# A change to a kernel

A Trainium2 kernel in raw Bass. Each change is traced through the code before it is run; then its result is given, and at the end why.

## The inputs

From the reference program:

~~~python
D_MODEL = 1024
BATCH = 1
SEQ = 256
DEPTH = 1
CHUNK = 64
CONV_A_GROUPS = 8
CONV_A_GROUP_DIM = D_MODEL // 16
CONV_A_DIM = CONV_A_GROUPS * CONV_A_GROUP_DIM
CONV_A_WIDTH = 3
DN_HEADS = 4
DN_HEAD_DIM = D_MODEL // 8
DN_DIM = DN_HEADS * DN_HEAD_DIM
DN_CONV_WIDTH = 4
MIX_DIM = CONV_A_DIM + DN_DIM
IN_PROJ_DIM = 3 * CONV_A_DIM + 4 * DN_DIM + 2 * DN_HEADS
N_GROUPS = 4
EXPERTS_PER_GROUP = 8
N_EXPERTS = N_GROUPS * EXPERTS_PER_GROUP
TOP_K = 2
EXPERT_FF = D_MODEL // 2
MOE_BLOCK = 128
EPS = 1e-6
DEPTH_2 = 2
N_EVEN = (DEPTH_2 + 1) // 2
N_ODD = DEPTH_2 // 2
RET_HEADS = 4
RET_DV = D_MODEL // 2 // RET_HEADS
RET_DK = RET_DV
ROPE_BASE = 10000.0
GLA_HEADS = 4
GLA_DV = D_MODEL // 2 // GLA_HEADS
GLA_DK = GLA_DV // 2
GLA_RANK = 16
GLA_TAU = 16.0
AB_IN = sum(AB_SIZES)
HGRN_DK = 128
HGRN_HEADS = D_MODEL // HGRN_DK
HGRN_DV = D_MODEL // HGRN_HEADS
C_IN = 4 * D_MODEL
D_FF = ((8 * D_MODEL // 3 + 255) // 256) * 256
N_EXPERTS_2 = 8
_drawn_inputs = setup_inputs
def setup_inputs(seed=0):
    out = dict(first_inputs(seed))
    for name, value in second_inputs(seed + 1).items():
        if name != "x":
            out[name + "_2"] = value
    return out
def setup_inputs(seed=0):
    import zlib
    import numpy as np
    out = dict(_drawn_inputs(seed))
    spreads = {}
    factors = {'norm_mix_g_2': 2.91,
     'norm_ffn_g_2': 9.13,
     'final_norm_g_2': 8.076,
     'gla_b_a2_2': 4.074,
     'ret_norm_g_2': 22.853,
     'gla_norm_g_2': 8.0,
     'hgrn_lb_logits_2': 8.0,
     'hgrn_norm_g_2': 30.417}
    for name, (base, spread) in spreads.items():
        noise = np.random.default_rng([zlib.crc32(name.encode()), seed]).standard_normal(out[name].shape)
        drawn = base * np.exp(spread * noise) if base else spread * noise
        out[name] = __import__('jax').numpy.asarray(drawn.astype(out[name].dtype))
    for name, factor in factors.items():
        out[name] = (out[name] * factor).astype(out[name].dtype)
    return out
~~~

## The kernel

This version passes the check below. Parts that the changes do not touch are left out, as marked.

~~~python
from contextlib import ExitStack
import concourse.bass as bass
from concourse import mybir
import numpy as np
F32 = mybir.dt.float32
F32R = mybir.dt.float32r
I32 = mybir.dt.int32
ALU = mybir.AluOpType
ACT = mybir.ActivationFunctionType
AX_X = mybir.AxisListType.X
EXP_LN = "natural_log_exp_and_others"
P = 128
T = 256
NT = T // P
D = 1024
# ... lines 16 to 19 left out
HC = H4 * T
# ... lines 21 to 30 left out
LEVELS = (32, 16, 8, 4, 2, 1)
# ... lines 32 to 35 left out
C_RET = C_LEVEL + len(LEVELS) * P
# ... lines 37 to 61 left out
def constants():
# ... lines 63 to 71 left out
    for n, s in enumerate(LEVELS):
# ... lines 73 to 96 left out
    def step(self):
        self.n += 1
        return self.sem, 1
    def name(self, what):
        assert (self.label, what) not in self.found, (self.label, what)
        self.found[self.label, what] = self.n
    def at(self, what):
        return self.sem, self.known[self.label, what] if self.known else 1
    def last(self, back=0):
        return self.sem, self.n - back
def program(nc, known, A):
    found = {}
    ctx = ExitStack()
    with ctx:
# ... lines 111 to 116 left out
        def two_views(name, shape, cuts):
            with ExitStack() as parts:
                rounded = [parts.enter_context(nc.sbuf_tensor(f"{name}_r{n}", [P, size], F32R))
                           for n, size in enumerate(cuts)]
# ... lines 121 to 125 left out
        small = sb("small", [P, SMALLS])
        ones = sb("ones", [P, P])
        zero1 = sb("zero1", [P, 4])
        ARENA = 20700
        ARENA_CUTS = [2400, 7984, 10240]
        arena, arena_r = two_views("arena", [P, ARENA], ARENA_CUTS)
        trips = sb("trips", [P, 2], I32)
        expert_of = sb("expert_of", [P, 8], I32)
        psum = ctx.enter_context(nc.psum_tensor("psum", [P, 8, 512], F32))
        eye = consts[:, C_EYE:C_EYE + P]
        group_ones = consts[:, C_GROUP:C_GROUP + P]
        causal = consts[:, C_CAUSAL:C_CAUSAL + P]
        before = consts[:, C_BEFORE:C_BEFORE + P]
        def level_mask(n):
            return consts[:, C_LEVEL + n * P:C_LEVEL + (n + 1) * P]
        def param(name, n=1, at=0):
            return small[:, SMALL[name] + at:SMALL[name] + at + n]
        def carve(at, n):
            assert at + n <= ARENA
            return arena[:, at:at + n]
        def carve_r(at, n):
            part = 0
            while at >= ARENA_CUTS[part]:
                at -= ARENA_CUTS[part]
                part += 1
            assert at + n <= ARENA_CUTS[part]
            return arena_r[part][:, at:at + n]
        def bank(b, n=1):
            return psum[:, b:b + n, :].rearrange("p b c -> p (b c)")
        def quarter(ap, r):
# ... lines 156 to 161 stand in the diff
            return mask.unsqueeze(1).to_broadcast([P, n, P])
        def blocks(ap):
            return ap.rearrange("p (n i) -> p n i", i=P)
        loaded_small = sem("loaded_small")
        loaded_consts = sem("loaded_consts")
        loaded_x = [sem(f"loaded_x_{r}") for r in range(4)]
        landed = {part: [sem(f"{part}_landed_{s}") for s in range(SLOTS)]
                  for part in ("one", "two")}
        gate_up_landed = [[sem(f"moe1_gate_up_landed_{s}_{half}") for half in range(2)] for s in range(4)]
        down_landed = [sem(f"moe1_down_landed_{x}") for x in range(2)]
        loaded_positions = sem("loaded_positions")
        out_written = sem("out_written")
        stages = ("mix1", "route1", "mix2", "ffn", "hgrn", "route2", "final")
        V = {s: steps(f"{s}_vector") for s in stages}
        S = {s: steps(f"{s}_scalar") for s in stages}
        E = {s: steps(f"{s}_tensor") for s in stages}
        G = {s: steps(f"{s}_pool") for s in stages}
        moe_sems = {}
        for m in ("moe1", "moe2"):
            moe_sems[m] = {w: sem(f"{m}_{w}") for w in (
                "gate_done", "up_done", "silu_done", "hidden_done", "hiddenT_done", "hiddenT_kept",
                "down_done", "y_kept", "shareT_done", "shareT_kept", "spread_done", "spread_added",
                "gathered", "gathered_kept", "pick_ready", "share_ready", "start")}
        moe2_used, y_more_kept = sem("moe2_used"), sem("moe2_y_more_kept")
        landed2 = [sem(f"moe2_landed_{s}") for s in range(SLOTS2)]
        def cols(w, c0, n=512):
            return w[:, c0:c0 + n].rearrange("(k p) n -> p k n", p=P), KC, n
        def rows(w, r0, k):
            return w[r0:r0 + k * P, :].rearrange("(k p) n -> p k n", p=P), k, D
        w_in, w_out = A["w_in"][0], A["w_out"][0]
# ... lines 192 to 207 left out
        for half in range(2):
# ... lines 209 to 222 left out
        def piece_used(name):
            stage = ("mix1" if name in order["one"] else "ffn" if name.startswith("ffn") else
                     "hgrn" if name[0] == "h" or name.startswith("out3") else "mix2")
            return E[stage].at(f"{name}_1")
# ... lines 227 to 245 left out
        def _(sp):
# ... lines 247 to 311 left out
            def moe2_load(e, at):
# ... lines 313 to 315 left out
                if what == "d":
                    quarter, half = n // 2, n % 2
                    size = Q // P * D // 2
                    r0 = c0 + quarter * Q
                    src = wd2[e, r0:r0 + Q, :].rearrange("e (p c) n -> p (e c n)", p=P)[:, half * size:(half + 1) * size]
                else:
                    size = 4 * Q
                    src = (wg2 if what == "g" else wu2)[e, n * P:(n + 1) * P, c0:c0 + size].rearrange("e p n -> p (e n)")
                sp.dma_start(chunk(at)[:, 0:size], src).then_inc(landed2[at % SLOTS2], 16)
# ... lines 325 to 383 left out
        def normed(dve, st, after=lambda r: None):
# ... lines 385 to 400 left out
        def tokens_hi(act, st):
            for r in range(4):
                act.wait_ge(*V[st].at(f"h{r}"))
                nc.scalar.activation(quarter(tok[0], r), quarter(hT, r), ACT.Copy).then_inc(*S[st].step())
# ... lines 405 to 409 left out
        def tokens_lo(dve, st):
            for r in range(4):
                dve.wait_ge(*S[st].at(f"tok_hi{r}"))
                nc.vector.tensor_tensor(quarter(tok[1], r), quarter(hT, r), quarter(tok[0], r).bitcast(F32),
                                        ALU.subtract).then_inc(*V[st].step())
# ... lines 415 to 430 left out
        def weights_hi_of(act, st, part, name, quarters, before=None):
# ... lines 432 to 434 left out
            for q in quarters:
# ... lines 436 to 438 left out
                nc.scalar.activation(w_hi[:, :, c], w[:, :, c], ACT.Copy).then_inc(*S[st].step())
                S[st].name(f"{name}_hi{q}")
        def weights_lo_of(eng, steps_of, st, part, name, quarters=range(4)):
            w = ring[:, slot_of(part, name), :].rearrange("p (k n) -> p k n", n=512)
            lo = ring_r[slot_of(part, name)][:, :].rearrange("p (k n) -> p k n", n=512)
            for q in quarters:
                eng.wait_ge(*S[st].at(f"{name}_hi{q}"))
                c = slice(q * P, (q + 1) * P)
                eng.tensor_tensor(lo[:, :, c], w[:, :, c], w_hi[:, :, c].bitcast(F32), ALU.subtract)\
                    .then_inc(*steps_of[st].step())
                steps_of[st].name(f"{name}_lo{q}")
        def lo_ready(st, name, q):
            return (V if name == "q" and q < 2 else G)[st].at(f"{name}_lo{q}")
        def project_first(pe, st, part, name, between=lambda: None):
            lo = ring_r[slot_of(part, name)][:, :].rearrange("p (k n) -> p k n", n=512)
            b0 = 2 * (proj_count[0] % 2)
            proj_count[0] += 1
            for half in range(2):
# ... lines 457 to 461 left out
                first_product(pe, st, lambda n: bank(b0 + half)[:, n * T:(n + 1) * T], (w_hi, lo),
# ... lines 463 to 466 left out
        def project(pe, st, part, name, free, quarters=range(4)):
            lo = ring_r[slot_of(part, name)][:, :].rearrange("p (k n) -> p k n", n=512)
            b0 = 2 * (proj_count[0] % 2)
            proj_count[0] += 3 in quarters
            for q in quarters:
# ... lines 472 to 475 left out
                pe.wait_ge(*G[st].at(f"{name}_lo{q}"))
                c = slice(q * P, (q + 1) * P)
                for k in range(KC):
                    mm = three(bank(b0 + half)[:, j * T:(j + 1) * T], (w_hi[:, k, c], lo[:, k, c]),
# ... lines 480 to 484 left out
            return b0
        def project_rows(pe, st, part, name, free, quarters=range(4)):
            lo = ring_r[slot_of(part, name)][:, :].rearrange("p (k n) -> p k n", n=512)
            b0 = 2 * (proj_count[0] % 2)
            proj_count[0] += 3 in quarters
            for half in sorted({q // 2 for q in quarters}):
                pe.wait_ge(*G[st].at(f"{name}_lo{2 * half + 1}"))
                c = slice(half * 256, (half + 1) * 256)
                for t in range(NT):
# ... lines 494 to 496 left out
                    ts = slice(t * P, (t + 1) * P)
                    for k in range(KC):
                        mm = three(bank(b0 + t)[:, c], (tok[0][:, k, ts], tok[1][:, k, ts]),
# ... lines 500 to 505 left out
            return b0
# ... lines 507 to 579 left out
        m1_X, m1_Y, m1_U = (carve(3120 + 3 * HC + 3072 + HC * n, HC) for n in range(3))
# ... lines 581 to 587 left out
        def mixer1_tensor(pe):
# ... lines 589 to 615 left out
            for h in range(H4):
                for t in range(NT):
                    mm = nc.tensor.matmul(inst(bank(4, 2), h, t), gv[:, h, t:t + 1].to_broadcast([P, P]), causal,
# ... lines 619 to 635 left out
            for h in range(H4):
                for t in range(NT):
                    mm = nc.tensor.matmul(inst(bank(4, 2), h, t), bv[:, h, t:t + 1].to_broadcast([P, P]), eye,
# ... lines 639 to 643 left out
            for h in range(H4):
                for t in range(NT):
                    mm = nc.tensor.matmul(inst(bank(6, 2), h, t), inst(m1_k, h, t), inst(m1_kb, h, t),
# ... lines 647 to 649 left out
            for h in range(H4):
                for t in range(NT):
                    mm = nc.tensor.matmul(inst(bank(4, 2), h, t), inst(m1_k, h, t), inst(m1_q, h, t),
                                          start=True, stop=True)
            mm.then_inc(*e.step())
            e.name("AT")
            proj("z", (0, 1))
            pe.wait_ge(*s.at("ya_sq"))
            for half in range(2):
                mm = nc.tensor.matmul(bank(2 + half), group_ones, m1_sq[0][:, half * 512:(half + 1) * 512],
                                      start=True, stop=True)
            mm.then_inc(*e.step())
            e.name("ya_sum")
            proj("z", (2, 3))
            pe.wait_ge(*s.at("z_1"))
            pe.wait_ge(*s.at("ya_ln"))
            for h in range(H4):
                for t in range(NT):
                    mm = nc.tensor.transpose(inst(bank(0, 2), h, t), inst(m1_k, h, t), eye)
            mm.then_inc(*e.step())
            e.name("krow")
            for h in range(H4):
                for t in range(NT):
                    mm = nc.tensor.transpose(inst(bank(2, 2), h, t), inst(m1_v, h, t), eye)
            mm.then_inc(*e.step())
            e.name("vrow")
            pe.wait_ge(*v.at("Y0"))
            pe.wait_ge(*v.at("AT"))
            for h in range(H4):
                for t in range(NT):
                    mm = nc.tensor.transpose(inst(bank(4, 2), h, t), inst(m1_Y, h, t), eye)
            mm.then_inc(*e.step())
            e.name("X0")
# ... lines 683 to 711 stand in the diff
            for h in range(H4):
                for t in range(NT):
                    mm = nc.tensor.matmul(inst(bank(2, 2), h, t), inst(m1_Y, h, t), inst(m1_vb, h, t),
                                          start=True, stop=True)
            mm.then_inc(*e.step())
            e.name("u")
            for h in range(H4):
                for t in range(NT):
                    mm = nc.tensor.matmul(inst(bank(0, 2), h, t), inst(m1_kbg, h, t), inst(m1_Y, h, t),
                                          start=True, stop=True)
            mm.then_inc(*e.step())
            e.name("wT")
            pe.wait_ge(*s.at("wT"))
            pe.wait_ge(*v.at("u"))
            pe.wait_ge(*v.at("qd"))
            out = OutProjection(pe, st, "one", "out1", m1_ycat, range(4), [v.at("ya_out")])
            for c in range(NCH):
                t, off = c // 2, (c % 2) * CH
                if c:
                    pe.wait_ge(*v.at(f"S{c - 1}"))
                    for h in range(H4):
                        mm = nc.tensor.matmul(bank(4)[:, h * P:(h + 1) * P], inst(m1_wT, h, t),
                                              m1_S[(c - 1) % 2][:, h * P:(h + 1) * P], start=True, stop=True)
                    mm.then_inc(*e.step())
                    e.name(f"vp{c}")
                    out.fill(1)
                    pe.wait_ge(*v.at(f"vn{c}"))
                if c < NCH - 1:
                    kd = (m1_kd, m1_kd2)[c % 2]
                    for h in range(H4):
                        mm = nc.tensor.matmul(bank(5)[:, h * P:(h + 1) * P], inst(kd, h, t), inst(m1_u, h, t),
# ... lines 743 to 745 left out
                for h in range(H4):
# ... lines 747 to 750 left out
                    mm = nc.tensor.matmul(o, inst(m1_u, h, t), inst(m1_AT, h, t)[:, off:off + CH],
# ... lines 752 to 762 left out
        def mixer1_scalar(act):
# ... lines 764 to 784 left out
            def keep(name, out, func=ACT.Copy, rounded=0):
                b0 = 2 * (PROJ1.index(name) % 2)
                for half in range(2):
# ... lines 788 to 790 left out
                    nc.scalar.activation(out(half), bank(b0 + half).rearrange("p (b t) -> p b t", t=T),
# ... lines 792 to 814 left out
            act.wait_ge(*v.at("gdiff"))
            nc.scalar.activation(m1_g[:, 64:80], m1_g[:, 64:80], ACT.Exp).then_inc(*s.step())
            s.name("gexp")
            act.wait_ge(*v.at("DT_raw"))
            nc.scalar.activation(m1_DT, m1_DT, ACT.Exp).then_inc(*s.step())
            s.name("DT")
            keep("a_c", lambda half: two(m1_ac, half))
            for n, (w, out) in enumerate((("q", m1_AT), ("k", m1_vb))):
                act.wait_ge(*e.at(f"{w}_sum"))
                nc.scalar.activation(out, bank(4 + 2 * n, 2), ACT.Ln, bias=eps_col).then_inc(*s.step())
                act.wait_ge(*s.last())
                nc.scalar.activation(out, out, ACT.Exp, scale=-0.5).then_inc(*s.step())
                s.name(f"{w}_rstd")
            keep("a_b", lambda half: two(m1_ab, half))
            act.wait_ge(*v.at("ya"))
            nc.scalar.activation(m1_sq[0], m1_ycat[:, 0:HC], ACT.Square).then_inc(*s.step())
            s.name("ya_sq")
            act.wait_ge(*e.at("ya_sum"))
            nc.scalar.activation(m1_ac, bank(2, 2), ACT.Ln, bias=eps_col, scale=1.0 / CH).then_inc(*s.step())
            s.name("ya_ln")
            act.wait_ge(*s.last())
            nc.scalar.activation(m1_ac, m1_ac, ACT.Exp, scale=-0.5).then_inc(*s.step())
            s.name("ya_rstd")
            keep("z", lambda half: two(m1_sz, half), ACT.Silu)
            act.preload_act_table_set(EXP_LN)
            act.wait_ge(*e.at("X0"))
            nc.scalar.activation(m1_X, bank(4, 2), ACT.Copy).then_inc(*s.step())
            s.name("X0")
            for n in range(1, len(LEVELS)):
                for half in range(2):
# ... lines 845 to 852 stand in the diff
            s.name("wT")
            act.wait_ge(*e.at(f"o{NCH - 1}"))
            nc.scalar.activation(m1_sq[1], bank(6, 2), ACT.Square).then_inc(*s.step())
            s.name("o_sq")
            act.wait_ge(*e.at("o_sum"))
            nc.scalar.activation(m1_X, bank(4, 2), ACT.Ln, bias=eps_col, scale=1.0 / P).then_inc(*s.step())
            act.wait_ge(*s.last())
            nc.scalar.activation(m1_X, m1_X, ACT.Exp, scale=-0.5).then_inc(*s.step())
            s.name("o_rstd")
        def mixer1_pool(pool):
            st = "mix1"
            g, v = G[st], V[st]
            pool.wait_ge(*v.at("q_lo0"))
            weights_lo_of(nc.gpsimd, G, st, "one", "q", (2, 3))
            for name in PROJ1[1:-2]:
                weights_lo_of(nc.gpsimd, G, st, "one", name)
            pool.wait_ge(loaded_consts, 16)
            for n in range(1, len(LEVELS)):
                if n == 1:
                    pool.wait_ge(*v.at("Y0"))
                else:
                    if n > 2:
                        pool.wait_ge(*E[st].at(f"U{n - 2}_1"))
                m = level_mask(len(LEVELS) - 1 - n)
# ... lines 877 to 882 stand in the diff
            nc.vector.memset(ones[:, :], 1.0).then_inc(*v.step())
            nc.vector.memset(eps_col, EPS).then_inc(*v.step())
            v.name("ready")
            dve.wait_ge(loaded_small, 16)
            for r in range(4):
                with_gain(dve, st, param("mix_g", 8), r, (loaded_x[r], 16))
            normed(dve, st)
            tokens_lo(dve, st)
            weights_lo_of(nc.vector, V, st, "one", "q", range(2))
            dve.wait_ge(*v.last())
            dve.wait_ge(loaded_consts, 16)
            nc.vector.memset(m1_convin[:, :, 0:3], 0.0).then_inc(*v.step())
            nc.vector.memset(m1_ahx[:, :, 0:2], 0.0).then_inc(*v.step())
            v.name("pads")
            dve.wait_ge(*e.at("tail"))
            lg = bank(6)[:, 0:16].rearrange("p (t n) -> p n t", n=8)
            nc.vector.tensor_copy(ht(gcol["beta"]), lg[:, 0:4, :]).then_inc(*v.step())
            nc.vector.tensor_tensor(ht(gcol["t3"]), lg[:, 4:8, :],
                                    param("dt_bias", 4).unsqueeze(2).to_broadcast([P, H4, NT]), ALU.add)\
                .then_inc(*v.step())
            dve.wait_ge(*v.last())
            nc.vector.scalar_tensor_tensor(gcol["t1"], gcol["t3"], -1.0, gcol["t3"], ALU.mult, ALU.min)\
                .then_inc(*v.step())
            v.name("logits")
            dve.wait_ge(*s.at("gates"))
            nc.vector.tensor_scalar(gcol["t0"], gcol["t0"], 1e37, 1.0, ALU.min, ALU.add).then_inc(*v.step())
            nc.vector.scalar_tensor_tensor(gcol["t3"], gcol["t3"], 0.0, gcol["t2"], ALU.max, ALU.add)\
                .then_inc(*v.step())
            dve.wait_ge(*v.last())
            nc.vector.reciprocal(gcol["beta"], gcol["t0"]).then_inc(*v.step())
# ... lines 913 to 937 left out
            nc.vector.tensor_tensor(gcol["kdec0"], gcol["gl"], gcol["gc"], ALU.subtract).then_inc(*v.step())
# ... lines 939 to 941 left out
            for h in range(H4):
                for t in range(NT):
                    nc.vector.tensor_scalar(inst(m1_DT, h, t), inst(bank(4, 2), h, t), ht(gcol["gc"])[:, h, t:t + 1],
                                            0.0, ALU.subtract, ALU.min).then_inc(*v.step())
# ... lines 946 to 990 left out
            nc.vector.tensor_tensor(m1_q, m1_q, m1_expG, ALU.mult).then_inc(*v.step())
            v.name("qd")
            dve.wait_ge(*s.at("ya_rstd"))
            for b in range(4):
                nc.vector.scalar_tensor_tensor(y[:, b, :], y[:, b, :], param("conv_a_g", 1, b),
                                               m1_ac[:, b * T:(b + 1) * T], ALU.mult, ALU.mult).then_inc(*v.step())
            v.name("ya_out")
            dve.wait_ge(*v.last())
            nc.vector.tensor_tensor(blocks(m1_Y), blocks(m1_LT), spread(level_mask(len(LEVELS) - 1)), ALU.mult)\
                .then_inc(*v.step())
            dve.wait_ge(*v.last())
            nc.vector.scalar_tensor_tensor(blocks(m1_Y), blocks(m1_Y), -1.0, spread(eye), ALU.mult, ALU.add)\
                .then_inc(*v.step())
            v.name("Y0")
            def by_token(out, in_, col):
                nc.vector.tensor_tensor(blocks(out), blocks(in_), gcol[col].unsqueeze(2).to_broadcast([P, 8, P]),
                                        ALU.mult).then_inc(*v.step())
            dve.wait_ge(*v.last())
            dve.wait_ge(*e.at("krow"))
            by_token(m1_kbg, bank(0, 2), "bg")
            by_token(m1_kd, bank(0, 2), "kdec0")
            for h in range(H4):
                nc.vector.tensor_copy(m1_g[:, 100 + 4 * h:104 + 4 * h], m1_expG[:, h * T + CH - 1:(h + 1) * T:CH])\
                    .then_inc(*v.step())
            dve.wait_ge(*v.last())
            by_token(m1_kd2, bank(0, 2), "kdec1")
            dve.wait_ge(*e.at("vrow"))
            by_token(m1_vb, bank(2, 2), "beta")
            v.name("kvrows")
            for n in range(1, len(LEVELS)):
                last = n == len(LEVELS) - 1
# ... lines 1022 to 1031 stand in the diff
            v.name("u")
            dve.wait_ge(*v.last())
            for c in range(NCH):
                t, off = c // 2, (c % 2) * CH
                if c:
                    dve.wait_ge(*e.at(f"vp{c}"))
                    u = per_head(m1_u)[off:off + CH, :, t * P:(t + 1) * P]
                    nc.vector.tensor_tensor(u, u, bank(4)[off:off + CH, :].rearrange("p (h n) -> p h n", n=P),
                                            ALU.subtract).then_inc(*v.step())
                    v.name(f"vn{c}")
                if c < NCH - 1:
                    dve.wait_ge(*e.at(f"Sp{c}"))
                    if c > 1:
                        dve.wait_ge(*e.at(f"o{c - 1}"))
                    for h in range(H4):
                        hs = slice(h * P, (h + 1) * P)
                        if c == 0:
                            nc.vector.tensor_copy(m1_S[0][:, hs], bank(5)[:, hs]).then_inc(*v.step())
                        else:
                            nc.vector.scalar_tensor_tensor(m1_S[c % 2][:, hs], m1_S[(c - 1) % 2][:, hs],
                                                           m1_g[:, 100 + 4 * h + c:101 + 4 * h + c], bank(5)[:, hs],
                                                           ALU.mult, ALU.add).then_inc(*v.step())
                    v.name(f"S{c}")
                    dve.wait_ge(*v.last())
            dve.wait_ge(*s.at("o_rstd"))
            yb = m1_ycat[:, HC:2 * HC]
            nc.vector.scalar_tensor_tensor(yb, bank(6, 2), param("dn_g"), m1_X, ALU.mult, ALU.mult).then_inc(*v.step())
            dve.wait_ge(*v.last())
            nc.vector.tensor_tensor(yb, yb, m1_sz, ALU.mult).then_inc(*v.step())
            v.name("y")
            add_residual(dve, st, "out1", "route1", param("ffn_g", 8))
# ... lines 1063 to 1159 left out
        def route_scalar(act, m, waits):
# ... lines 1161 to 1171 left out
            for half in range(2):
                for t in range(NT):
# ... lines 1174 to 1176 left out
                    if m.groups:
                        nc.scalar.activation(row.rearrange("p (k b c) -> p k b c", k=KC, b=KC)[:, :, 4 * half:4 * half + 4, :],
                                             bank(4 + 2 * t + half).rearrange("p (b c k) -> p k b c", b=4, k=KC),
                                             ACT.Copy, scale=by_token_).then_inc(*s.step())
                    else:
                        nc.scalar.activation(row[:, half * 512:half * 512 + 512], bank(4 + 2 * t + half),
                                             ACT.Copy, scale=by_token_).then_inc(*s.step())
# ... lines 1184 to 1192 left out
        def route_vector(dve, m):
# ... lines 1194 to 1219 left out
            if g:
# ... lines 1221 to 1223 left out
                nc.vector.tensor_tensor(gd, lg[:, :, 0:g], top.unsqueeze(2).to_broadcast([P, NT, g]), ALU.subtract)\
# ... lines 1225 to 1244 left out
            nc.vector.tensor_tensor(w[:, 520:522], top2, top, ALU.subtract).then_inc(*v.step())
# ... lines 1246 to 1281 left out
            else:
# ... lines 1283 to 1301 left out
                for t in range(NT):
                    per_item(inner, g2[:, t, :])
                    do(nc.vector.tensor_tensor(m.by_pass(m.slot)[:, t], inner.unsqueeze(1).to_broadcast([P, m.passes, n]),
                                               base, ALU.subtract))
# ... lines 1306 to 1400 left out
        def moe_scalar(act, m):
# ... lines 1402 to 1409 left out
            def keep_share(i):
                act.wait_ge(sem_["shareT_done"], i + 2)
                act.wait_ge(sem_["spread_done"], i * 4 + 1)
                nc.scalar.activation(q_shareT, bank(4)[0:PC, 0:T], ACT.Copy).then_inc(sem_["shareT_kept"], 1)
            def keep_gathered(i):
                act.wait_ge(sem_["gathered"], i + 2)
                nc.scalar.activation(q_Xg, bank(7), ACT.Copy).then_inc(sem_["gathered_kept"], 1)
            def keep_hidden(i):
                act.wait_ge(sem_["hiddenT_done"], i + 2)
                act.wait_ge(sem_["down_done"], i + 1)
                nc.scalar.activation(q_hidT.rearrange("p (f c) -> p f c", f=4),
                                     bank(6).rearrange("p (f c) -> p f c", f=4)[:, :, 0:PC], ACT.Copy)\
# ... lines 1422 to 1427 left out
            with nc.Fori(0, n, engines=[act.engine], hint_back_edge=True) as i:
# ... lines 1429 to 1434 left out
                nc.scalar.activation(q_y[:, 0:512], bank(2)[0:PC, :], ACT.Copy)
                nc.scalar.activation(q_y[:, 512:1024], bank(2)[PC:2 * PC, :], ACT.Copy).then_inc(sem_["y_kept"], 1)
# ... lines 1437 to 1514 left out
        def moe2_tensor(pe):
# ... lines 1516 to 1528 left out
            def gate_or_up(i, what, b, ks):
                Q = BLOCKS2[b][1]
                b0 = 0 if what == "g" else 3
                for k in ks:
# ... lines 1533 to 1535 left out
                    for j in range(2):
                        for n in range(4):
                            h, a = n // 2, n % 2
                            x = k * C2 + a * MORE
                            mm = nc.tensor.matmul(bank(b0 + j)[n * MORE:(n + 1) * MORE, 0:Q], z_Xg[:, x:x + MORE],
                                                  w[:, (2 * h + j) * Q:(2 * h + j + 1) * Q],
                                                  start=(k == 0), stop=(k == KC - 1))
                    if is_large(i):
                        for q in range(4):
                            x = k * C2 + MAIN
                            mm = nc.tensor.matmul(bank(b0 + 2)[q * MORE:(q + 1) * MORE, 0:Q], z_Xg[:, x:x + MORE],
# ... lines 1547 to 1567 left out
            def hidden_transposed(i, b):
                Q = BLOCKS2[b][1]
                b0 = 3 if b == 0 else 0
                pe.wait_ge(sem_["hidden_done"], i * 2 + b + 2)
                for j in range(3 if is_large(i) else 2):
                    for c in range(Q // P):
                        mm = nc.tensor.transpose(bank(b0 + j)[:, c * P:(c + 1) * P],
                                                 z_hid[:, j * 512 + c * P:j * 512 + (c + 1) * P], eye)
                mm.then_inc(sem_["hiddenT_done"], 1)
            def down(i, b, quarters):
                Q = BLOCKS2[b][1]
                n_c = Q // P
                pe.wait_ge(sem_["hiddenT_kept"], i * 2 + b + 2)
                for q in quarters:
# ... lines 1582 to 1585 left out
                    for c in range(n_c):
                        first, last = b == 0 and q == 0 and c == 0, b == 1 and q == 3 and c == n_c - 1
                        def rows_of(half, n0, n):
                            flat = c * D + half * 512 + n0
                            size = n_c * D // 2
                            return chunk(at + flat // size)[:, flat % size:flat % size + n]
# ... lines 1592 to 1637 left out
        def moe2_scalar(act):
# ... lines 1639 to 1641 left out
            def silu(i, b):
                Q = BLOCKS2[b][1]
# ... lines 1644 to 1649 left out
            def keep_share(i):
                act.wait_ge(sem_["shareT_done"], i + 2)
                act.wait_ge(sem_["spread_done"], i * 4 + 1)
                nc.scalar.activation(x_shareT, bank(5)[:, 0:T], ACT.Copy).then_inc(sem_["shareT_kept"], 1)
            def keep_gathered(i):
                C = slots_of(i)
                for r in range(2):
# ... lines 1657 to 1659 left out
                    nc.scalar.activation(kept, out, ACT.Copy).then_inc(sem_["gathered_kept"], 1)
            def keep_hidden(i, b):
                Q = BLOCKS2[b][1]
                b0 = 3 if b == 0 else 0
                act.wait_ge(sem_["hiddenT_done"], i * 2 + b + 2)
                for j in range(3 if is_large(i) else 2):
                    ins = nc.scalar.activation(z_hidT[:, j * 512:j * 512 + Q], bank(b0 + j)[:, 0:Q], ACT.Copy)
                ins.then_inc(sem_["hiddenT_kept"], 1)
            def keep_y(i):
                act.wait_ge(moe2_used, (i + 1) * len(LOADS2))
                act.wait_ge(sem_["spread_done"], i * 4 + 5)
                for h in range(2):
                    ins = nc.scalar.activation(x_y[0:MAIN, h * 512:(h + 1) * 512], bank(6)[h * MAIN:(h + 1) * MAIN, :],
                                               ACT.Copy)
# ... lines 1674 to 1688 left out
        def moe2_vector(dve):
# ... lines 1690 to 1705 left out
            def hidden(i, b):
                Q = BLOCKS2[b][1]
# ... lines 1708 to 1749 left out
        c_w = [carve(0, HC), carve(HC, HC)]
        c_qt, c_kt, c_AT = (carve(HC * n, HC) for n in (2, 3, 4))
        c_kd = [carve(HC * 5, HC), carve(HC * 6, HC)]
        c_S = [carve(HC * 7, 512), carve(HC * 7 + 512, 512)]
        y_cat = carve(HC * 8, KC * T)
        c_small = carve(HC * 20, 128)
        c_decay = c_small[:, 0:16]
        c_retk = c_small[:, 16:24]
        c_lb, c_omlb, c_kscale = c_small[:, 24:32], c_small[:, 32:40], c_small[:, 64:72]
        NL = len(LEVELS)
        c_early, c_late = (hT[:, 4 * n:4 * n + 4, :].rearrange("p k t -> p (k t)") for n in range(2))
        BANK_USES = ["r0", "r1", "r2", "kr"] + [f"r{n}" for n in range(3, NL + 1)]
        class Gated:
            def __init__(self, st, tag, nb, q, k, g, v, gate, y, gain):
                self.st, self.tag, self.nb = st, tag, nb
                self.q, self.k, self.g, self.v, self.gate, self.y, self.gain = q, k, g, v, gate, y, gain
                self.N = nb * T
                self.w = [w[:, 0:self.N] for w in c_w]
                self.padded = nb == 2
                self.kl = c_early[:, 0:self.N]
                self.eg = c_early[:, 512:1024] if self.padded else c_late
                self.qd = c_late if g is not None else c_qt
            def head(self, ap, h):
                at = h % 2 * 2 + h // 2 if self.padded else h
                return ap[:, at * T:(at + 1) * T]
            def keys(self, ap, h):
                at = h // 2 if self.padded else h
                return ap[:, at * T:(at + 1) * T]
            def decayed(self, n):
                if self.padded:
# ... lines 1780 to 1797 stand in the diff
            return 4 + 2 * (BANK_USES.index(use) % 2)
        def wait_for_bank(pe, x, use):
            at = BANK_USES.index(use)
            if at >= 2:
                before_ = BANK_USES[at - 2]
                pe.wait_ge(*(S[x.st].at(x.tag + "kd") if before_ == "kr" else V[x.st].at(f"{x.tag}taken{before_[1:]}")))
        def gated_tensor_round(pe, x, n):
            v, tag = V[x.st], x.tag
            if n == 3:
                pe.wait_ge(*v.at(tag + "kl"))
                wait_for_bank(pe, x, "kr")
                k_rows(pe, x, x.kl, bank_of("kr"))
            if n == 0:
                pe.wait_ge(*v.at(tag + "ready"))
                k, q = x.k, c_qt if x.padded else x.q
            else:
# ... lines 1814 to 1820 stand in the diff
            act.wait_ge(*v.at(f"{x.tag}d{n}"))
            nc.scalar.activation(w, w, ACT.Exp).then_inc(*s.step())
            s.name(f"{x.tag}w{n}")
            if n == 1:
                act.wait_ge(*v.at(x.tag + "last"))
                nc.scalar.activation(x.kl, x.kl, ACT.Exp).then_inc(*s.step())
                s.name(x.tag + "el")
                nc.scalar.activation(x.eg, x.g, ACT.Exp).then_inc(*s.step())
                s.name(x.tag + "eg")
        def gated_scalar_rows(act, x):
            s = S[x.st]
            for b in range(x.N // 512):
                act.wait_ge(*E[x.st].at(f"{x.tag}kr{b}"))
                for half in range(2):
                    nc.scalar.activation(c_kd[half][:, b * 512:(b + 1) * 512], bank(bank_of("kr") + b), ACT.Copy,
                                         scale=consts[:, C_HALF + half:C_HALF + half + 1]).then_inc(*s.step())
            s.name(x.tag + "kd")
        def gated_difference(dve, x, n):
            v = V[x.st]
            size = LEVELS[n - 1]
            w = x.w[n % 2]
            edge = x.g.rearrange("p (b i) -> p b i", i=2 * size)[:, :, size - 1:size]\
                .to_broadcast([P, x.N // (2 * size), size])
            nc.vector.tensor_tensor(older(w, size), edge, older(x.g, size), ALU.subtract).then_inc(*v.step())
            nc.vector.tensor_tensor(newer(w, size), newer(x.g, size), edge, ALU.subtract).then_inc(*v.step())
            v.name(f"{x.tag}d{n}")
        def masked_queries(dve, x, w, out, half):
            for par in range(2):
                nc.vector.scalar_tensor_tensor(half(parity(out, par)), half(x.q),
                                               consts[:, C_HALF + par:C_HALF + par + 1], half(w),
                                               ALU.mult, ALU.mult).then_inc(*V[x.st].step())
        def gated_vector_round(dve, x, n):
# ... lines 1853 to 1858 left out
            if n == 0:
                chunks = x.g.rearrange("p (b i) -> p b i", i=CH)
                nc.vector.tensor_tensor(x.kl.rearrange("p (b i) -> p b i", i=CH),
                                        chunks[:, :, CH - 1:CH].to_broadcast([P, x.N // CH, CH]), chunks,
                                        ALU.subtract).then_inc(*v.step())
                v.name(tag + "last")
                return
            size = LEVELS[n - 1]
# ... lines 1867 to 1871 left out
            if x.padded:
                masked_queries(dve, x, w, q, lambda ap: newer(ap, size))
            else:
                nc.vector.tensor_tensor(newer(q, size), newer(x.q, size), newer(w, size), ALU.mult).then_inc(*v.step())
            nc.vector.tensor_tensor(older(k, size), older(x.k, size), older(w, size), ALU.mult).then_inc(*v.step())
# ... lines 1877 to 1893 left out
        def take_scores(dve, x, n):
            e, v = E[x.st], V[x.st]
            b0 = bank_of(f"r{n}")
            dve.wait_ge(*e.at(f"{x.tag}r{n}"))
            if n == 0:
                nc.vector.tensor_tensor(blocks(c_AT), blocks(bank(b0, 2)), spread(eye), ALU.mult).then_inc(*v.step())
            else:
                dve.wait_ge(*v.at(f"{x.tag}taken{n - 1}"))
                size = LEVELS[n - 1]
                mask = newer(level_mask(n - 1), size).bitcast(I32).unsqueeze(1)\
                    .to_broadcast([P, 8, P // (2 * size), size])
                at, new = (newer(ap, size).rearrange("p (n b) i -> p n b i", n=8) for ap in (c_AT, bank(b0, 2)))
                nc.vector.copy_predicated(at, mask, new).then_inc(*v.step())
            v.name(f"{x.tag}taken{n}")
        def k_rows(pe, x, k, b0=4):
            e = E[x.st]
            for b in range(x.N // 512):
                for j in range(4):
                    mm = nc.tensor.transpose(bank(b0 + b)[:, j * P:(j + 1) * P],
# ... lines 1913 to 1919 left out
        def attend_tensor(pe, x, out=None):
# ... lines 1921 to 1926 left out
            def add_to_state(c):
# ... lines 1928 to 1930 left out
                for h in range(H4):
                    kd = x.keys(c_kd[c % 2], h)[:, t * P:(t + 1) * P]
# ... lines 1933 to 1944 left out
            for c in range(NCH):
# ... lines 1946 to 1954 left out
                for h in range(H4):
                    o = bank(6 + t)[:, h * P + off:h * P + off + CH]
                    if c:
                        nc.tensor.matmul(o, c_S[(c - 1) % 2][:, h * P:(h + 1) * P],
                                         x.head(x.qd, h)[:, c * CH:(c + 1) * CH], start=True, stop=False)
                    mm = nc.tensor.matmul(o, value(h, t), inst(c_AT, h, t)[:, off:off + CH],
# ... lines 1961 to 2008 left out
        def keep_banks(act, st, name, names, base, out, func=ACT.Copy, scale=1.0, parts=range(2)):
            e, s = E[st], S[st]
            b0 = 2 * ((base + names.index(name)) % 2)
            for half in parts:
                round_next(act, st, "two", names, name, half)
                act.wait_ge(*e.at(f"{name}_{half}"))
                nc.scalar.activation(out(half), bank(b0 + half), func, scale=scale).then_inc(*s.step())
# ... lines 2016 to 2026 left out
        def mixer2_tensor(pe):
# ... lines 2028 to 2095 left out
            scores(pe, RET, "r0", a_k, a_q, 6)
# ... lines 2097 to 2103 left out
        def mixer2_scalar(act, waits):
# ... lines 2105 to 2144 left out
            for half, (name, out, scale) in enumerate((("bqk_0", b_q, 64 ** -0.5), ("bqk_1", b_k, 1.0))):
                round_next(act, st, "two", PROJ2, "bqk", half)
                act.wait_ge(*e.at(name))
                nc.scalar.activation(out, bank(2 * (B2 % 2) + half), ACT.Copy, scale=scale).then_inc(*s.step())
                s.name(name)
                if half == 0:
                    act.wait_ge(*e.at("low"))
                    nc.scalar.activation(b_low[0:16, :], bank(6)[0:16, 0:T], ACT.Copy).then_inc(*s.step())
# ... lines 2153 to 2176 left out
            for b in range(2):
                act.wait_ge(*e.at(f"akr{b}"))
                for half in range(2):
                    for h in (2 * b, 2 * b + 1):
                        nc.scalar.activation(c_kd[half][:, h * T:(h + 1) * T],
                                             bank(4 + b)[:, (h % 2) * T:(h % 2 + 1) * T], ACT.Copy,
# ... lines 2183 to 2188 left out
        def mixer2_pool(pool):
            for name in ("bqk", "bv", "aq", "ak", "bg", "av", "ag"):
                weights_lo_of(nc.gpsimd, G, "mix2", "two", name)
        def mixer2_vector(dve):
# ... lines 2193 to 2242 left out
            do(nc.vector.scalar_tensor_tensor(b_g, b_g, 0.0, c_qt[:, 0:512], ALU.min, ALU.subtract))
# ... lines 2244 to 2363 left out
        def ffn_scalar(act):
            st = "ffn"
            e, s, v = E[st], S[st], V[st]
            def split(n):
# ... lines 2368 to 2371 left out
                nc.scalar.activation(hi, src, ACT.Copy).then_inc(*s.step())
                s.name(f"w_hi{n}")
            def hidden_hi(c):
                act.wait_ge(*v.at(f"hid{c}"))
                if c >= 2:
                    act.wait_ge(*e.at(f"ffn_d{c - 2}_1"))
                nc.scalar.activation(f_hid_hi[c % 2], f_hid[c % 2], ACT.Copy).then_inc(*s.step())
# ... lines 2379 to 2396 left out
        def ffn_weights_lo(dve, n):
            src, lo, hi, _, _ = ffn_unit(n)
            dve.wait_ge(*S["ffn"].at(f"w_hi{n}"))
            nc.vector.tensor_tensor(lo, src, hi.bitcast(F32), ALU.subtract).then_inc(*V["ffn"].step())
            V["ffn"].name(f"w_lo{n}")
        def ffn_vector(dve):
# ... lines 2403 to 2406 left out
            def hidden_lo(c):
                dve.wait_ge(*s.at(f"hid_hi{c}"))
                if c >= 2:
                    dve.wait_ge(*e.at(f"ffn_d{c - 2}_1"))
                nc.vector.tensor_tensor(f_hid_lo[c % 2], f_hid[c % 2], f_hid_hi[c % 2].bitcast(F32), ALU.subtract)\
                    .then_inc(*v.step())
                v.name(f"hid_lo{c}")
            def after(what, c):
                if what == "u":
                    dve.wait_ge(*s.at(f"silu{c}"))
                    dve.wait_ge(*e.at(f"ffn_gu{c}_1"))
# ... lines 2418 to 2427 left out
            dve.wait_ge(*e.at(f"ffn_d{FFC - 1}_1"))
# ... lines 2429 to 2438 left out
        for half in range(2):
# ... lines 2440 to 2541 left out
        def hgrn_pool(pool):
            for name in ("hf0", "hq0", "hi0", "hg0", "hf1", "hq1", "hi1", "hg1"):
                weights_lo_of(nc.gpsimd, G, "hgrn", "two", name)
        def hgrn_vector(dve):
# ... lines 2546 to 2555 left out
            do(nc.vector.tensor_tensor(l0, lb[:, 0:8], m, ALU.subtract))
            do(nc.vector.tensor_tensor(l1, lb[:, 8:16], m, ALU.subtract))
# ... lines 2558 to 2566 left out
            do(nc.vector.tensor_tensor(c_lb, l1, l0, ALU.subtract))
# ... lines 2568 to 2658 left out
def laid_out(inputs):
# ... lines 2660 to 2665 left out
    def every(v):
        return np.broadcast_to(v.reshape(1, -1), (P, v.size))
# ... lines 2668 to 2703 left out
~~~

## The check

Each version is built for the chip and then run in the instruction-level simulator with its race detector on. The run must end, and the outputs must be finite and agree with the reference within bounds. A version can fail by a data race, a semaphore race, a deadlock, NaN or inf, wrong values, a read of memory that it has not written, or a refusal by the build. The simulator fills memory that was never written with NaN and refuses most reads of bytes that still belong to an earlier tile. The race detector takes semaphore waits and drains, with what follows from them, as order. Queue order serves between TensorE's matmuls and transposes, except in the row-tile case below; on another engine it does not order a compute instruction's write after an earlier compute instruction's read, whatever the distance. It also counts as data races, when nothing orders them, two engines on one PSUM bank and 32-partition quadrant, reads included; two matmuls from different row tiles of one tiling mode into one bank and quadrant; and two Pool instructions in which different Q7 cores both read or both write the same 16 partitions, the cores being counted from each operand's start partition. A wait on an engine's compute instruction covers its earlier compute instructions. Most reads of SBUF or PSUM bytes last written under another tensor's name are refused, padding included.

## Change 1, to the kernel above

~~~diff
--- before.py
+++ after.py
@@ -156,6 +156,10 @@
             return ap[:, 2 * r:2 * r + 2, :]
         def per_head(ap):
             return ap.rearrange("p (h t) -> p h t", h=H4)
+        def older(ap, size):
+            return ap.rearrange("p (b i) -> p b i", i=2 * size)[:, :, 0:size]
+        def newer(ap, size):
+            return ap.rearrange("p (b i) -> p b i", i=2 * size)[:, :, size:2 * size]
         def inst(ap, h, t):
             return ap[:, h * T + t * P:h * T + t * P + P]
         def spread(mask, n=8):
@@ -683,29 +687,31 @@
             pe.wait_ge(*s.at("X0"))
             for n in range(1, len(LEVELS)):
                 mt = m1_mt[n % 2]
+                size = LEVELS[len(LEVELS) - 1 - n]
                 pe.wait_ge(*G[st].at(f"MT{n}"))
                 if n > 1:
                     pe.wait_ge(*v.at(f"Y{n - 1}"))
                 for half in range(2):
                     for j in range(4):
                         c = half * 512 + j * P
-                        mm = nc.tensor.matmul(bank(4, 2)[:, c:c + P], mt[:, c:c + P], m1_X[:, c:c + P],
-                                              start=True, stop=True)
+                        mm = nc.tensor.matmul(older(bank(4, 2)[:, c:c + P], size), mt[:, c:c + P],
+                                              older(m1_X[:, c:c + P], size), start=True, stop=True)
                     mm.then_inc(*e.step())
                     e.name(f"U{n}_{half}")
                 last = n == len(LEVELS) - 1
                 if n == 1:
                     pe.wait_ge(*v.at("kvrows"))
                     pe.wait_ge(*v.at("AT"))
+                pe.wait_ge(*G[st].at(f"cleared{n}"))
                 for half in range(2):
                     pe.wait_ge(*s.at(f"U{n}_{half}"))
                     for j in range(4):
                         c = half * 512 + j * P
                         if not last:
-                            nc.tensor.matmul(bank(6, 2)[:, c:c + P], m1_Y[:, c:c + P], m1_U[:, c:c + P],
-                                             start=True, stop=True)
-                        mm = nc.tensor.matmul(bank(0, 2)[:, c:c + P], m1_U[:, c:c + P], m1_Y[:, c:c + P],
-                                              start=True, stop=True)
+                            nc.tensor.matmul(older(bank(6, 2)[:, c:c + P], size), m1_Y[:, c:c + P],
+                                             older(m1_U[:, c:c + P], size), start=True, stop=True)
+                        mm = nc.tensor.matmul(newer(bank(0, 2)[:, c:c + P], size), m1_U[:, c:c + P],
+                                              newer(m1_Y[:, c:c + P], size), start=True, stop=True)
                     mm.then_inc(*e.step())
                     e.name(f"Z{n}_{half}")
             pe.wait_ge(*v.at(f"Y{len(LEVELS) - 1}"))
@@ -845,8 +851,9 @@
                     act.wait_ge(*e.at(f"U{n}_{half}"))
                     if n > 1:
                         act.wait_ge(*e.at(f"Z{n - 1}_{half}"))
-                    nc.scalar.activation(m1_U[:, half * 512:(half + 1) * 512], bank(4 + half), ACT.Copy)\
-                        .then_inc(*s.step())
+                    size = LEVELS[len(LEVELS) - 1 - n]
+                    nc.scalar.activation(older(m1_U[:, half * 512:(half + 1) * 512], size),
+                                         older(bank(4 + half), size), ACT.Copy).then_inc(*s.step())
                     s.name(f"U{n}_{half}")
             act.wait_ge(*e.at("wT"))
             nc.scalar.activation(m1_wT, bank(0, 2), ACT.Copy).then_inc(*s.step())
@@ -877,6 +884,10 @@
                 nc.gpsimd.tensor_tensor(blocks(m1_mt[n % 2]), blocks(m1_LT), spread(m), ALU.mult)\
                     .then_inc(*g.step())
                 g.name(f"MT{n}")
+                if n > 1:
+                    pool.wait_ge(*E[st].at(f"Z{n - 1}_1"))
+                nc.gpsimd.memset(newer(m1_U, LEVELS[len(LEVELS) - 1 - n]), 0.0).then_inc(*g.step())
+                g.name(f"cleared{n}")
         def mixer1_vector(dve):
             st = "mix1"
             e, s, v = E[st], S[st], V[st]
@@ -1022,10 +1033,12 @@
                 for half in range(2):
                     dve.wait_ge(*e.at(f"Z{n}_{half}"))
                     c = slice(half * 512, (half + 1) * 512)
+                    size = LEVELS[len(LEVELS) - 1 - n]
                     if not last:
-                        nc.vector.tensor_tensor(m1_X[:, c], m1_X[:, c], bank(6 + half), ALU.subtract)\
-                            .then_inc(*v.step())
-                    nc.vector.tensor_tensor(m1_Y[:, c], m1_Y[:, c], bank(half), ALU.subtract).then_inc(*v.step())
+                        x = older(m1_X[:, c], size)
+                        nc.vector.tensor_tensor(x, x, older(bank(6 + half), size), ALU.subtract).then_inc(*v.step())
+                    y = newer(m1_Y[:, c], size)
+                    nc.vector.tensor_tensor(y, y, newer(bank(half), size), ALU.subtract).then_inc(*v.step())
                 v.name(f"Y{n}")
             dve.wait_ge(*e.at("u"))
             nc.vector.tensor_copy(m1_u, bank(2, 2)).then_inc(*v.step())
@@ -1780,18 +1793,14 @@
                     return c_kt[:, n % 2 * 512:n % 2 * 512 + 512], c_qt
                 z = (c_kt, c_qt)[n % 2]
                 return z, z
-        def older(ap, size):
-            return ap.rearrange("p (b i) -> p b i", i=2 * size)[:, :, 0:size]
-        def newer(ap, size):
-            return ap.rearrange("p (b i) -> p b i", i=2 * size)[:, :, size:2 * size]
         def parity(ap, par):
             return ap[:, par * 512:(par + 1) * 512]
-        def scores(pe, x, name, k, q, b0):
+        def scores(pe, x, name, k, q, b0, part=lambda ap: ap):
             for h in range(H4):
                 for t in range(NT):
                     ts = slice(t * P, (t + 1) * P)
-                    mm = nc.tensor.matmul(inst(bank(b0, 2), h, t), x.keys(k, h)[:, ts], x.head(q, h)[:, ts],
-                                          start=True, stop=True)
+                    mm = nc.tensor.matmul(part(inst(bank(b0, 2), h, t)), x.keys(k, h)[:, ts],
+                                          part(x.head(q, h)[:, ts]), start=True, stop=True)
             mm.then_inc(*E[x.st].step())
             E[x.st].name(x.tag + name)
         def bank_of(use):
@@ -1814,7 +1823,8 @@
                 pe.wait_ge(*v.at(f"{tag}z{n}"))
                 k, q = x.decayed(n)
             wait_for_bank(pe, x, f"r{n}")
-            scores(pe, x, f"r{n}", k, q, bank_of(f"r{n}"))
+            scores(pe, x, f"r{n}", k, q, bank_of(f"r{n}"),
+                   (lambda ap: newer(ap, LEVELS[n - 1])) if n else lambda ap: ap)
         def gated_scalar_round(act, x, n):
             s, v = S[x.st], V[x.st]
             w = x.w[n % 2]
~~~

### Trace

1. The hunks in order.
- Helpers `older` and `newer` move up to sit beside `per_head`.
- In `mixer1_tensor`, U writes `older` columns of banks 4-5. Z writes `older` columns of banks 6-7 and `newer` columns of banks 0-1. A wait on `cleared{n}` is added.
- In `mixer1_scalar`, only `older` columns move from bank 4+half to `m1_U`.
- In `mixer1_pool`, a wait on `Z{n-1}_1` is added, then a memset of `newer(m1_U, size)` named `cleared{n}`.
- In `mixer1_vector`, X is updated on `older` columns and Y on `newer` columns.
- The old helper definitions are removed, and `scores` gains `part`.
- `gated_tensor_round` passes `newer` when n > 0.

2. Sizes. `LEVELS` has six entries, so n runs 1 to 5 and `LEVELS[5 - n]` gives 2, 4, 8, 16, 32. The mask is `level_mask(len(LEVELS) - 1 - n)`, the same index. Y0 uses index 5, size 1. So X and Y enter trip n block-diagonal with blocks of `size`: 2 at n=1, 8 at n=3, 32 at n=5. With P=128 the views are [128, 32, 2], [128, 8, 8] and [128, 2, 32], 64 columns each. Output and moving shapes agree.

3. Is half of U really enough? `m1_Y` begins as eye minus masked LT, so it is the transposed inverse, with older rows and newer columns. `matmul(out, mt, m1_X)` gives mt.T @ X, where mt.T has newer rows and older columns. X is block-diagonal, so row `older` of X has entries only in `older` columns. The product is zero in every newer column. The numbers dropped are exact zeros.

4. X update: Y.T @ U has only older columns nonzero, because U does. It is stored in `older(bank(6, 2)...)` and subtracted from `older(m1_X)`; the vector engine reads `older(bank(6 + half), size)`. Same set.
Y update: U.T @ Y. U has entries only in newer rows, and Y restricted to those rows is nonzero only in newer columns. It is written, read and subtracted at `newer`. Same set again. No unwritten PSUM column is read.

5. The stationary operand of the Y update is still the full `m1_U[:, c:c + P]`, newer columns included. Who writes those? The Pool memset. At n=1 it clears columns 2,3,6,7 and so on, while ScalarE writes 0,1,4,5. At n=2 it clears 4-7, 12-15, and ScalarE writes 0-3, 8-11. At n=5 it clears 32-63 and 96-127. Together they cover the tile on each trip, with no NaN and no stale value. TensorE waits both `G[st].at(f"cleared{n}")` and `s.at(f"U{n}_{half}")` before Z.

6. Could the memset hit live U data? At n=2 columns 4,5 hold U1. `pool.wait_ge(*E[st].at(f"Z{n - 1}_1"))` covers all reads of both halves in trip n-1. Those Z matmuls waited for both ScalarE writes, so that write is ordered as well.
In the other direction, ScalarE at n=2 writes columns 2,3, which Pool cleared at n=1. It waits `Z{n - 1}_{half}`, and Z1_0 was issued after the wait on `cleared1`. Ordered. Within a trip the two engines write disjoint elements, though interleaved in steps of 8 bytes at n=1; no byte is shared.

7. First trip: the n=1 memset has only the `Y0` wait, while the first ScalarE write formerly followed X0, krow and vrow. Does `m1_U` overlap something in use in between? `HC` is 1024, so `m1_U` is 11312 to 12336, beside `m1_Y` at 10288. After Y0 the vector engine reads `m1_expG` and gate columns. The old ScalarE write did not wait for `kvrows`, so those cannot overlap it in a passing version. TensorE still reads `m1_k`, `m1_v` and the z projection operands. The carve lines for `m1_k` and `m1_v` are left out. Y0 follows `ya_rstd` and `ya_out`, so `m1_ac` and `m1_sq[0]` uses are over. Nothing printed shows an overlap.

8. Deadlock: Pool order is MT1, cleared1, MT2, wait Z1_1, cleared2, MT3, up to cleared5. Z1 needs cleared1, which needs only Y0. U2 needs MT2, which precedes the Z1_1 wait. Z2 needs cleared2, after Z1_1. MT3 waits U1_1, already past. Trip 5: cleared5 needs Z4_1, and Z5 needs cleared5. There is no cycle. `name` keys `cleared1` to `cleared5` are unique, and counts are looked up through `at`, so the extra Pool steps shift them safely.

9. Bank conflicts: the vector engine reads 6 and 0 after Z{n}_0 while TensorE writes 7 and 1. The next writes to 6 and 0 follow `Y{n}`. Bank 4+half is read by ScalarE after U{n}_{half}; U{n+1} follows Y{n}, which follows Z{n}, which waited for ScalarE's U{n}. The chain still holds with narrower accesses. All matmuls are `start=True, stop=True`, so the Trainium skill's PSUM rule that the first matmul clears the whole bank's bits harms no open sum here.

10. Legality: the memset is SBUF only, since GpSimd may not touch PSUM. The new PSUM writes are fp32 with partitions from dim 0. Strided columns cost speed, not correctness. The Pool operands all start at partition 0, so each core keeps its own 16 partitions.

11. Python names: in `mixer1_vector`, `y = newer(...)` rebinds `y`, used earlier as `y[:, b, :]`. Its definition is in left-out lines. If it were an enclosing variable the assignment would break the earlier use; the later code uses only `yb`. The 3-D use next to `conv_a_g` fits a local view of `m1_ycat`. `x` and `size` are assigned before use.

12. Gated scores: n=1 has size 32 and n=6 has size 1, view [128, 64, 1]. For n > 0 `take_scores` reads `newer(ap, size)` with the same `LEVELS[n - 1]`, and copies under a newer mask. For n=0 it reads the whole bank, and the identity `part` writes it all. The RET call uses the default and is unchanged. Queries are written at `newer(q, size)`, exactly the columns now streamed, while keys stay full as the stationary operand.
The helpers are defined before every use, and the lambda is called at once, so its `n` is right.

13. Weighing: no certain fault was found. The riskiest new access is the Pool memset of `m1_U`, closed by the `Z{n - 1}_1` wait on one side and the `cleared{n}` wait on the other. What remains is a possible unseen overlap of `m1_U` with `m1_v` or projection buffers in trip 1, and the unseen `y`. The forecast is a pass.

Verdict before the run: it passes the check (chance of passing: 84 in 100).

### Result

The version passed the check. It also gave the right result on a Trainium2 chip.

## Why change 1 passed

A near version produced NaN or inf:

~~~text
NonfiniteError: psum has 4513 nonfinite elements, 13.7725830078125%
~~~

From that version to this one:

~~~diff
--- before.py
+++ after.py
@@ -703,4 +703,5 @@
                     pe.wait_ge(*v.at("kvrows"))
                     pe.wait_ge(*v.at("AT"))
+                pe.wait_ge(*G[st].at(f"cleared{n}"))
                 for half in range(2):
                     pe.wait_ge(*s.at(f"U{n}_{half}"))
@@ -884,4 +885,8 @@
                     .then_inc(*g.step())
                 g.name(f"MT{n}")
+                if n > 1:
+                    pool.wait_ge(*E[st].at(f"Z{n - 1}_1"))
+                nc.gpsimd.memset(newer(m1_U, LEVELS[len(LEVELS) - 1 - n]), 0.0).then_inc(*g.step())
+                g.name(f"cleared{n}")
         def mixer1_vector(dve):
             st = "mix1"
~~~

At n=1, `size` is 2, so ScalarE copies only columns 0,1,4,5 and so on into `m1_U`. The matmul into `newer(bank(0, 2)[:, c:c + P], size)` still takes all 128 columns of `m1_U[:, c:c + P]` as its stationary operand. Each column of that operand becomes an output partition, so the other half must hold zeros.

`nc.gpsimd.memset(newer(m1_U, LEVELS[len(LEVELS) - 1 - n]), 0.0)` supplies them, and TensorE waits for `cleared{n}`. From n=2 the clear must also erase old values, such as U1 in columns 4,5; the wait on `Z{n - 1}_1` holds it until they have been read. ScalarE writes the complementary columns.

The near version lacks exactly the memset and both waits. Its message reports nonfinite elements in `psum`: likely the bank 0-1 product, since `newer` columns of `m1_U` held nothing written for this use. The message names neither bank nor instruction. Whether those bytes were untouched NaN or old arena contents is not shown.

The deciding rule comes from the code: narrowing the write of a buffer leaves a full-width stationary read in need of the rest. The dropped products are exact zeros by block structure, so the result is unchanged. The kernel before the change copied whole banks into `m1_U`, which covered every column.

The trace in hindsight. The forecast was right. Step 5 decided it: it found the full stationary read of `m1_U` and the memset that fills the columns ScalarE no longer writes. Steps 6 and 8 closed its ordering and the possible cycle. Step 7 rested on the left-out placement of `m1_k`, `m1_v` and the projection operands, and step 11 on the left-out definition of `y`. The simulator pass settles both doubts for the check, and the chip run gave the right result.

To carry over. When a change narrows what is written into a buffer that a matmul still loads whole as its stationary operand, list who fills the remaining columns on every trip, and the waits before that fill and after it.
